# A change to a kernel

A Trainium2 kernel in raw Bass. Each change is traced through the code before it is run; then its result is given, and at the end why.

## The inputs

From the reference program:

~~~python
D_MODEL = 1024
BATCH = 1
SEQ = 1024
DEPTH = 2
N_A = max(1, DEPTH // 2)
N_B = DEPTH - N_A
D_CONV = D_MODEL
CONV_K = 3
N_HEADS = 16
HEAD_DIM = D_MODEL // N_HEADS
D_ATTN = N_HEADS * HEAD_DIM
Q_BLOCK = 128
EPS = 1e-6
DEPTH_2 = 1
CHUNK = 64
POOL_WINDOWS = (2, 4, 8, 16)
N_POOL_GROUPS = len(POOL_WINDOWS)
POOL_GROUP_DIM = D_MODEL // 8
POOL_DIM = N_POOL_GROUPS * POOL_GROUP_DIM
N_HEADS_2 = 8
HEAD_DIM_2 = D_MODEL // 16
V_HEAD_DIM = 2 * HEAD_DIM_2
QK_DIM = N_HEADS_2 * 2 * HEAD_DIM_2
V_DIM = N_HEADS_2 * V_HEAD_DIM
IN_DIM = POOL_DIM + 2 * QK_DIM + V_DIM
D_FF = 4 * D_MODEL
N_BRANCHES = 2
_drawn_inputs = setup_inputs
def setup_inputs(seed=0):
    out = dict(first_inputs(seed))
    for name, value in second_inputs(seed + 1).items():
        if name != "x":
            out[name + "_2"] = value
    return out
def setup_inputs(seed=0):
    import zlib
    import numpy as np
    out = dict(_drawn_inputs(seed))
    spreads = {}
    factors = {'a_mod_b': 3.24,
     'a_norm_g': 3.092,
     'kv_mod_b': 8.0,
     'kv_norm_g': 8.0,
     'b_mod_b': 7.354,
     'b_norm_g': 8.0,
     'g_k_2': 3.519,
     'g_sub_2': 2.973,
     'b_gate_2': 8.0,
     'pool_scale_2': 3.918}
    for name, (base, spread) in spreads.items():
        noise = np.random.default_rng([zlib.crc32(name.encode()), seed]).standard_normal(out[name].shape)
        drawn = base * np.exp(spread * noise) if base else spread * noise
        out[name] = __import__('jax').numpy.asarray(drawn.astype(out[name].dtype))
    for name, factor in factors.items():
        out[name] = (out[name] * factor).astype(out[name].dtype)
    return out
~~~

## The kernel

This version passes the check below. Parts that the changes do not touch are left out, as marked.

~~~python
from contextlib import ExitStack
import numpy as np
import concourse.bass as bass
from concourse import mybir
F32 = mybir.dt.float32
F32R = mybir.dt.float32r
ALU = mybir.AluOpType
ACT = mybir.ActivationFunctionType
AX_X = mybir.AxisListType.X
ds = bass.ds
P = 128
D = 1024
S = 1024
KT = D // P
ST = S // P
HALF = 512
# ... lines 17 to 19 left out
HD = 64
# ... lines 21 to 23 left out
C_KV = C_AOUT + KT
C_QZ = C_KV + 2 * KT
C_BOUT = C_QZ + 2 * KT
# ... lines 27 to 33 left out
C_FF = C_WO + KT
# ... lines 35 to 46 left out
K_ID, K_TRI, K_BD, K_DIST, K_LAM = 0, 128, 256, 384, 384 + S
NC_ = K_LAM + 4 * HD
# ... lines 49 to 55 stand in the diff
_at = (1, 1, 1)
for _name, *_k in _USES:
# ... lines 58 to 65 left out
        self.eng, self.sem, self.n = eng, sem, 0
# ... lines 67 to 81 left out
def blocks_of(t, g):
    return range(4 * g, min(t + 1, 4 * g + 4))
GROUPS = np.cumsum([len(range(0, t + 1, 4)) for t in range(ST)]).tolist()
# ... lines 85 to 91 stand in the diff
    with ExitStack() as ctx:
        def sem(name):
# ... lines 94 to 100 stand in the diff
            return t
        X_AT = at[0]
        X = place("X", KT * S)
        HH = place("HH", KT * S, F32R)
        HL = place("HL", KT * S, F32R)
        WR0 = place("WR0", D)
# ... lines 107 to 119 stand in the diff
        NLAM = place("NLAM", 1)
        GQ8 = place("GQ8", 1)
        GS8 = place("GS8", 1)
        ATT0 = at[0]
        TMP = [place(f"TMP{i}", S + (0 if i in (2, 3) else PADW)) for i in range(5)]
        T = [t[:, 0:S] for t in TMP]
# ... lines 126 to 137 stand in the diff
        YPL = place("YPL", 4 * S, F32R, r)
        MXH = place("MXH", 4 * S, F32R, r)
        MXL = place("MXL", 4 * S, F32R, r)
# ... lines 141 to 158 stand in the diff
        dQR, dKR, dVR = ([nc.alloc_sbuf_tensor_at(f"d{n}{i}", [P, S], F32, offset=a[i]) for i in range(2)]
                         for n, a in zip(("QR", "KR", "VR"), raw_at))
        dSQ, dRS, dP1 = (place("d" + n, S, F32, r) for n in ("SQ", "RS", "P1"))
# ... lines 162 to 166 left out
        PS = ctx.enter_context(nc.psum_tensor("PS", [P, 8 * HALF], F32))
        PAIR = [PS[:, p * S:(p + 1) * S] for p in range(4)]
        OSUM = (S + HALF, 2 * S + HALF)
        TB = 3 * S
# ... lines 171 to 182 stand in the diff
            return t[:, i * S:(i + 1) * S] if isinstance(i, int) else t[:, ds(i * S, S)]
        def col(t, i):
# ... lines 185 to 194 left out
        w_hi = sem("w_hi")
        w_lo = sem("w_lo")
        chunk_done = sem("chunk_done")
        free = [sem(f"free{p}") for p in range(3)]
# ... lines 199 to 219 left out
        kv_vh = sem("kv_vh")
        st_k = sem("st_k")
        st_v = sem("st_v")
        b_ld = sem("b_ld")
        b_sg = sem("b_sg")
# ... lines 225 to 231 stand in the diff
        b_atl = sem("b_atl")
        b_av = sem("b_av")
        b_o = sem("b_o")
        b_st = sem("b_st")
# ... lines 236 to 275 left out
        def _(sp):
# ... lines 277 to 306 left out
            sp.wait_ge(sq_added, 2 * KT)
            with sp.Fori(0, KT) as i:
# ... lines 309 to 322 stand in the diff
                    if k >= 4:
# ... lines 324 to 330 stand in the diff
            load_w(C_QZ + 3)
# ... lines 332 to 338 stand in the diff
            attention_b(0, 0, first=True)
# ... lines 340 to 349 stand in the diff
                load_w(c + (C_BOUT + 2))
            with sp.Fori(0, 4) as c:
                load_w(c + (C_POOL + 2))
            with sp.Fori(0, KT // 2) as i:
                for m in range(2):
# ... lines 355 to 357 left out
                    sp.dma_start(row(g_a, 2 * i + m), T[2]).then_inc(ga_st, 16)
# ... lines 359 to 411 left out
        def _(pe):
# ... lines 413 to 418 left out
            def step(c, slot, pair, RH, RL, k, nk=KT):
                if k == 0:
                    pe.wait_ge(w_hi, c + 1)
                    pe.wait_ge(w_lo, c + 1)
                b = slice(k * P, (k + 1) * P)
                last = mm3(pair * S, WH[slot][:, b], WL[slot][:, b], RH, RL, k, k == 0, k == nk - 1)
                if k == nk - 1:
                    last.then_inc(chunk_done, 1)
# ... lines 427 to 457 left out
            for k in range(KT):
                pe.wait_ge(sq, k + 1)
                for h in (HALF, 0) if k == KT - 1 else (0, HALF):
                    last = pe.matmul(PS[:, 2 * S + h:2 * S + h + HALF], ONES[:, :], T[2 + k % 2][:, h:h + HALF],
# ... lines 462 to 478 left out
            def kv_chunks(i, first=False):
                def turn_values():
                    pe.wait_ge(free[0], i + (u[0] + 1))
                    pe.wait_ge(free[2], i + u[2])
                    for t in range(ST):
                        b = slice(t * P, (t + 1) * P)
                        last = pe.transpose(PS[:, 2 * S + t * P:2 * S + (t + 1) * P], VST[:, b], IDF[:, :])
# ... lines 486 to 488 left out
                else:
                    chunk(2 * i + C_KV, 0, 0, i + u[0])
                    pe.wait_ge(free[1], i + u[1])
                    for k in range(KT):
                        if k == 2:
                            turn_values()
                        step(2 * i + (C_KV + 1), 1, 1, HH, HL, k)
# ... lines 496 to 508 stand in the diff
                if t == 1:
                    parts = [parts[i] for i in (0, 3, 4, 5, 1, 2)]
                for i, (kb, v, a) in enumerate(parts):
                    r = 1 if kb == t else 0
                    last = pe.matmul(PS[:, OB + (2 * n + r) * P:OB + (2 * n + 2) * P], v[:, kb * P:(kb + 1) * P],
                                     a[:, (2 * kb + r) * P:(2 * kb + 2) * P], start=(i == 0), stop=(i == len(parts) - 1))
                return last
            def next_chunk(c, slot, name, k):
                if k == 0:
                    pe.wait_ge(free[0], USED["bout" if name == "y" else name][0])
                pe.wait_ge(f_lo, FILL[name] + k + 1)
                step(c, slot, 0, HH, HL, k)
# ... lines 521 to 577 stand in the diff
                    attention_b(2 * i + (1 + m), 1 - m)
            attention_b(KT - 1, 1, fill=False)
# ... lines 580 to 594 left out
            for g in range(4):
# ... lines 596 to 601 left out
                last = mm3((g % 2) * S, WH[cg % 2][:, b], WL[cg % 2][:, b], MXH, MXL, g, True, True)
# ... lines 603 to 632 left out
                def turn(s, g):
                    if s < 0 and first or g >= len(GROUP_BLOCKS[s % ST]):
                        return
                    pe.wait_ge(d_a, ST * j + (s + 1))
                    if not (first and s == 0 and g == 0):
                        pe.wait_ge(d_atl, NG * j + (group_index(s) + g))
                    for n, kb in enumerate(blocks_of(s % ST, g)):
                        last = pe.transpose(PS[:, TB + n * P:TB + (n + 1) * P], dP0[s % 2][:, kb * P:(kb + 1) * P], IDF[:, :])
                    last.then_inc(d_t, 1)
# ... lines 642 to 672 left out
                def steps(n):
                    nonlocal k
                    for _ in range(n if fill else 0):
                        c = k // KT
                        if k % KT == 0:
                            pe.wait_ge(free[0], used + (1 + c))
                        step(3 * j + (C_QKV2 + 3 + c), (C_QKV2 + 3 * par + 3 + c) % 2, 0, HH, HL, k % KT)
                        k += 1
# ... lines 681 to 735 left out
        def _(act):
# ... lines 737 to 752 left out
            def operand_hi(name, k, own):
                if k < KT - 2:
                    times = (1 + (k % 4 < 2)) * (name == "ab") + k // 4 + 1
                    act.wait_ge(back[k % 4], 16 * times)
                src = STG[name][k % 4] if k < KT - 2 else own[k % 2]
                act.activation(kt(HH, k), src[:, :], ACT.Identity).then_inc(f_hi, 1)
            def split_w1():
                act.wait_ge(ld_w, 32)
                act.activation(WH[1][:, :], WR0[:, :], ACT.Identity).then_inc(w_hi, 1)
            act.wait_ge(ld_cb, 16)
            act.activation(TP, CB, ACT.Sigmoid).then_inc(s_sig, 1)
# ... lines 764 to 769 stand in the diff
                    act.wait_ge(sq_added, k - 1)
# ... lines 771 to 776 left out
            with act.Fori(0, KT) as j:
                act.wait_ge(chunk_done, 4 * j + 2)
# ... lines 779 to 804 left out
            with act.Fori(0, KT) as i:
                act.wait_ge(chunk_done, 2 * i + (C_KV + 2))
# ... lines 807 to 814 stand in the diff
                split_w(2 * i + (C_KV + 3), 1)
            fill_hi("qz", 5 * KT)
            act.wait_ge(f_lo, FILL["qz"] + KT)
            act.wait_ge(chunk_done, C_QZ + 2)
            act.activation(bQH[0][:, :], PAIR[0], ACT.Identity).then_inc(b_qh, 1)
            split_w(C_QZ + 2, 0)
# ... lines 821 to 864 stand in the diff
                for m in range(2):
                    attention_b(2 * i + (1 + m), 1 - m)
# ... lines 867 to 956 left out
                def turned(s, g):
                    if s < 0 and first or g >= len(GROUP_BLOCKS[s % ST]):
                        return
                    bl = blocks_of(s % ST, g)
                    act.wait_ge(d_t, NG * j + (group_index(s) + g + 1))
                    if g == 0 and s % 2 == 0 and not (first and s < 4):
                        act.wait_ge(d_av, ST // 2 * j + s // 2 - 1)
                    act.activation(at_blocks(ATH[s // 2 % 2], s % 2, bl[0], bl[-1] + 1), turned_blocks(len(bl)),
                                   ACT.Identity).then_inc(d_ath, 1)
# ... lines 966 to 1054 left out
        def _(dve):
# ... lines 1056 to 1060 left out
            def low(dst, value, high):
                return dve.tensor_tensor(dst, value, high.bitcast(F32), ALU.subtract)
# ... lines 1063 to 1087 left out
            def operand_lo(name, k, own):
                dve.wait_ge(f_hi, FILL[name] + k + 1)
                src = STG[name][k % 4] if k < KT - 2 else own[k % 2]
                low(kt(HL, k), src[:, :], kt(HH, k)).then_inc(f_lo, 1)
# ... lines 1092 to 1094 left out
                if done:
                    ins.then_inc(mod_ready, 1)
# ... lines 1097 to 1103 stand in the diff
            dve.wait_ge(s_sig, 1)
            dve.tensor_tensor(CB, CB, TP, ALU.mult).then_inc(s_sc, 1)
            dve.wait_ge(s_sc, 1)
            def modulation(dst, weights):
                dve.tensor_tensor_reduce(out=weights, in0=weights, in1=CB, scale=1.0, scalar=0.0, op0=ALU.mult, op1=ALU.add,
                                         accum_out=dst).then_inc(mod_done, 1)
# ... lines 1110 to 1156 left out
            def new_residual(name, base, gate, added):
                links(dve.memset(T[1], 0.0))
                with dve.Fori(0, KT // 2) as i:
                    for m in range(2):
# ... lines 1161 to 1163 left out
                        if gate is None:
                            dve.tensor_tensor(x, PAIR[s], x, ALU.add).then_inc(free[s], 1)
                        else:
                            mul_add(x, PAIR[s], col(MOD, 2 * i + (gate + m)), x).then_inc(free[s], 1)
                        add_square(2 * i + (added + m), T[1], T[2 + m])
            new_residual("aout", C_AOUT, 2 * KT, KT)
            dve.wait_ge(mod_ready, 1)
# ... lines 1171 to 1177 stand in the diff
            dve.wait_ge(f_lo, FILL["qz"] + KT)
            for c in bC:
                links(dve.memset(c[:, S:S + 1], 1.0))
            def queries_lo(j, par):
                dve.wait_ge(b_qh, j + 1)
                low(bQL[par][:, :], PAIR[0], bQH[par][:, :]).then_inc(free[0], 1)
            def gate(j, par):
                pair = 1 if isinstance(j, int) and j == 0 else 0
                dve.wait_ge(b_sg, j + 1)
                dve.tensor_tensor(bZS[par][:, :], PAIR[pair], bZS[par][:, :], ALU.mult).then_inc(free[pair], 1)
            queries_lo(0, 0)
# ... lines 1189 to 1230 stand in the diff
                for m in range(2):
                    attention_b(2 * i + (1 + m), 1 - m)
# ... lines 1233 to 1258 left out
            for g, w in enumerate(POOL_W):
# ... lines 1260 to 1262 left out
                while sh < w:
                    dst = TMP[1] if cur is not TMP[1] else TMP[0]
# ... lines 1265 to 1306 left out
                def turned(s, g):
                    if s < 0 and first or g >= len(GROUP_BLOCKS[s % ST]):
                        return
                    bl = blocks_of(s % ST, g)
                    dve.wait_ge(d_ath, NG * j + (group_index(s) + g + 1))
                    b = (s % 2, bl[0], bl[-1] + 1)
                    low(at_blocks(ATL[s // 2 % 2], *b), turned_blocks(len(bl)), at_blocks(ATH[s // 2 % 2], *b)).then_inc(d_atl, 1)
                def outputs(s):
                    if s % 2 == 0 or s < 0 and first:
                        return
                    o = OB + s // 2 % 2 * 2 * P
                    t = s % ST
                    dve.wait_ge(d_av, ST // 2 * j + (s + 1) // 2)
                    if s == 1 and not first:
                        dve.wait_ge(d_st, 16 * j)
                    dve.tensor_copy(dOT[par if s >= 0 else nxt][:, (t - 1) * P:(t + 1) * P], PS[:, o:o + 2 * P]).then_inc(d_o, 1)
# ... lines 1323 to 1377 left out
            for n in range(KT):
                s = n % 2
                gate, part = T[n % 2], T[2 + n % 2]
# ... lines 1381 to 1406 left out
        def _(pool):
            def split_w(c, slot):
                pool.wait_ge(w_hi, c + 1)
                pool.tensor_tensor(WL[slot][:, :], WR0[:, :], WH[slot][:, :].bitcast(F32), ALU.subtract).then_inc(w_lo, 1)
            last = C_QZ + 3
            with pool.Fori(0, last // 2) as i:
                for m in range(2):
# ... lines 1414 to 1433 stand in the diff
                        split_w(2 * i + (first + m), (first + m) % 2)
                if (last - first) % 2:
                    split_w(last - 1, (last - 1) % 2)
            def halve_bias(par):
                pool.tensor_scalar(dBIAS[par][:, :], dBIAS[1 - par][:, :], 0.5, None, ALU.mult).then_inc(d_bias, 1)
# ... lines 1439 to 1462 left out
def kernel(**inputs):
# ... lines 1464 to 1466 left out
    ain, kv, qz = _chunks(f["a_w_in"][0]), _chunks(f["w_kv"]), _chunks(f["b_w_qz"][0])
    win, gate = _chunks(f["w_in_2"][0]), _chunks(f["w_gate_2"][0])
# ... lines 1469 to 1497 left out
    two = lambda v: np.concatenate([v, v])
    cols = {
        "mod_b": np.concatenate([f["a_mod_b"][0], f["kv_mod_b"], f["b_mod_b"][0]]),
        "a_g": f["a_norm_g"], "kv_g": f["kv_norm_g"], "b_g": f["b_norm_g"], "conv": f["a_conv_w"][0],
        "final_g": f["final_norm_g"], "mix_g": f["g_mix_2"], "pool_scale": f["pool_scale_2"],
        "gq": two(f["g_q_2"][0]), "gk": two(f["g_k_2"][0]), "gsub": f["g_sub_2"], "b_gate": f["b_gate_2"],
        "ffn_g": f["g_ffn_2"],
# ... lines 1505 to 1528 left out
~~~

## The check

Each version is built for the chip and then run in the instruction-level simulator with its race detector on. The run must end, and the outputs must be finite and agree with the reference within bounds. A version can fail by a data race, a semaphore race, a deadlock, NaN or inf, wrong values, a read of memory that it has not written, or a refusal by the build. The simulator fills memory that was never written with NaN and refuses most reads of bytes that still belong to an earlier tile. The race detector takes semaphore waits and drains, with what follows from them, as order. Queue order serves between TensorE's matmuls and transposes, except in the row-tile case below; on another engine it does not order a compute instruction's write after an earlier compute instruction's read, whatever the distance. It also counts as data races, when nothing orders them, two engines on one PSUM bank and 32-partition quadrant, reads included; two matmuls from different row tiles of one tiling mode into one bank and quadrant; and two Pool instructions in which different Q7 cores both read or both write the same 16 partitions, the cores being counted from each operand's start partition. A wait on an engine's compute instruction covers its earlier compute instructions. Most reads of SBUF or PSUM bytes last written under another tensor's name are refused, padding included.

## Change 1, to the kernel above

~~~diff
--- before.py
+++ after.py
@@ -49,7 +49,7 @@
 POOL_W = (2, 4, 8, 16)
 PADW = 16
 LAMBDA_INIT = 0.2
-_USES = (("ain", 16, 16, 0), ("aout", 4, 4, 0), ("kv", 8, 8, 8), ("qz", 15, 65, 64),
+_USES = (("ain", 16, 16, 0), ("aout", 4, 4, 0), ("kv", 8, 8, 8), ("qz", 1, 65, 64),
          ("bout", 4, 4, 0), ("pool", 2, 2, 0), ("ga", 4, 4, 0), ("gp", 8, 8, 0),
          ("qkv2", 24, 64, 0), ("ab", 4, 4, 0), ("wo", 4, 4, 0), ("ff", 32, 32, 0))
 USED = {}
@@ -85,7 +85,13 @@
 NG = GROUPS[-1]
 D_STEPS = (0, 3, 3, 2, 3, 5, 3, 5)
 GROUP_BLOCKS = [[blocks_of(t, g) for g in range(1 + t // 4)] for t in range(ST)]
-B_STEPS = (1, 2, 2, 1, 1, 1, 0, 0) * 2
+B_FILL = ((2, 3, 2, 1, 0), (5, 0, 3, 0, 0), (4, 0, 2, 1, 1), (5, 2, 4, 0, 0),
+          (6, 2, 3, 2, 0), (8, 3, 4, 0, 0), (9, 0, 0, 4, 5), (8, 4, 3, 0, 0))
+B_HALF = {2: 0, 4: 1, 6: 2, 7: 3}
+NB = 2 * NG
+def pair_group(t, h, g=0):
+    t0 = t % ST
+    return NB * ((t - t0) // ST) + 2 * (GROUPS[t0] - len(GROUP_BLOCKS[t0])) + h * len(GROUP_BLOCKS[t0]) + g
 def group_index(s):
     return NG * (s // ST) + (GROUPS[s % ST - 1] if s % ST else 0)
 def block_kernel(nc, xt, cb, vecs, consts, mods, wst, out):
@@ -94,7 +100,7 @@
             return ctx.enter_context(nc.semaphore(name))
         at = [nc.sbuf_base]
         def place(name, cols, dt=F32, where=at):
-            where[0] = (where[0] + 31) // 32 * 32
+            where[0] = (where[0] + 127) // 128 * 128
             t = nc.alloc_sbuf_tensor_at(name, [P, cols], dt, offset=where[0])
             where[0] += cols * 4
             assert where[0] <= nc.sbuf_usable_end, (name, where[0] - nc.sbuf_usable_end)
@@ -107,13 +113,15 @@
         WH = [place(f"WH{i}", D, F32R) for i in range(2)]
         WL = [place(f"WL{i}", D, F32R) for i in range(2)]
         VEC = place("VEC", NV)
-        at[0] = (at[0] + 31) // 32 * 32
+        at[0] = (at[0] + 127) // 128 * 128
         MOD_AT = at[0]
         MOD = place("MOD", N_MODS)
         COEF = place("COEF", 4 * KT + 32)
         IDF = place("IDF", P)
         IDR = place("IDR", P, F32R)
         TRIR = place("TRIR", P, F32R)
+        IDRS = place("IDRS", P, F32R)
+        TRIRS = place("TRIRS", P, F32R)
         ONES = place("ONES", P)
         SM = place("SM", 16)
         EPSC = place("EPSC", 1)
@@ -126,12 +134,13 @@
         TP = TMP[4][:, PADW:]
         SCR0 = at[0]
         CB = T[1]
-        MRAW = nc.alloc_sbuf_tensor_at("MRAW", [P, 2 * KT * D], F32, offset=(SCR0 + 31) // 32 * 32)
+        MRAW = nc.alloc_sbuf_tensor_at("MRAW", [P, 2 * KT * D], F32, offset=(SCR0 + 127) // 128 * 128)
         MR = T[0]
         GH = place("GH", KT * S, F32R)
         GL = place("GL", KT * S, F32R)
         r = [SCR0]
-        KSH, KSL, VSH, VSL = (place(n, S, F32R, r) for n in ("KSH", "KSL", "VSH", "VSL"))
+        KSH, KSL = (place(n, S, F32R, r) for n in ("KSH", "KSL"))
+        VS = place("VS", 2 * S, F32R, r)
         VST = place("VST", S, F32, r)
         r = [SCR0]
         YPH = place("YPH", 4 * S, F32R, r)
@@ -141,18 +150,20 @@
         r = [ATT0]
         bQH, bQL = ([place(f"b{n}{i}", S, F32R, r) for i in range(2)] for n in ("QH", "QL"))
         bZS = [place(f"bZS{i}", S, F32, r) for i in range(2)]
-        bKH, bKL, bVH, bVL = ([place(f"b{n}{i}", S, F32R, r) for i in range(2)] for n in ("KH", "KL", "VH", "VL"))
+        bKH, bKL = ([place(f"b{n}{i}", S, F32R, r) for i in range(2)] for n in ("KH", "KL"))
+        bV = [place(f"bV{i}", 2 * S, F32R, r) for i in range(2)]
         bC = [place(f"bC{i}", S + 8, F32, r) for i in range(2)]
-        bB = [place(f"bB{i}", S, F32, r) for i in range(4)]
-        XAT = (X_AT + 31) // 32 * 32
+        bB = [[place(f"bB{i}{h}", S, F32, r) for h in range(2)] for i in range(2)]
+        bOT = place("bOT", 2 * P, F32, r)
+        XAT = (X_AT + 127) // 128 * 128
         ATH = [nc.alloc_sbuf_tensor_at(f"ATH{i}", [P, 2 * S], F32R, offset=XAT + 8 * S * i) for i in range(2)]
         ATL = [nc.alloc_sbuf_tensor_at(f"ATL{i}", [P, 2 * S], F32R, offset=XAT + 8 * S * (2 + i)) for i in range(2)]
         r = [ATT0]
-        slots = (ATT0 + 31) // 32 * 32
+        slots = (ATT0 + 127) // 128 * 128
         STG = {name: [nc.alloc_sbuf_tensor_at(f"STG{name}{i}", [P, S], F32, offset=slots + 4 * S * n)
-                      for i, n in enumerate(places)] for name, places in (("y", (6, 8, 10, 12)), ("ab", (0, 2, 4, 6)))}
+                      for i, n in enumerate(places)] for name, places in (("y", (6, 8, 10, 11)), ("ab", (0, 2, 4, 6)))}
         r = [ATT0]
-        ATT = (ATT0 + 31) // 32 * 32
+        ATT = (ATT0 + 127) // 128 * 128
         dQH, dQL, dKH, dKL, dVH, dVL = ([place(f"d{n}{i}", S, F32R, r) for i in range(2)]
                                         for n in ("QH", "QL", "KH", "KL", "VH", "VL"))
         raw_at = [[ATT + (2 * n + i) * 4 * S for i in range(2)] for n in (1, 3, 5)]
@@ -171,12 +182,19 @@
         OB = 3 * S + HALF
         def scratch(name):
             return nc.dram_tensor(name, [KT, P, S], F32, kind="Internal").ap()
-        k_hi, k_lo, v_hi, v_lo = (scratch(n) for n in ("k_hi", "k_lo", "v_hi", "v_lo"))
+        k_hi, k_lo = (scratch(n) for n in ("k_hi", "k_lo"))
+        v_hl = nc.dram_tensor("v_hl", [KT, P, 2 * S], F32, kind="Internal").ap()
         y_b, m_p, g_a, y_d, x_b, x_d = (scratch(n) for n in ("y_b", "m_p", "g_a", "y_d", "x_b", "x_d"))
         def at_blocks(t, r, lo, hi):
             return t[:, :].rearrange("p (k r q) -> p k r q", r=2, q=P)[:, lo:hi, r, :]
-        def turned_blocks(n):
-            return PS[:, TB:TB + n * P].rearrange("p (k q) -> p k q", q=P)
+        def turned_blocks(n, base=TB):
+            return PS[:, base:base + n * P].rearrange("p (k q) -> p k q", q=P)
+        def turn_bank(t, h, g, single):
+            return TB if single or pair_group(t, h, g) % 2 == 0 else HALF
+        def value_weights(V, kb, h):
+            return V[:, (2 * kb + h) * P:(2 * kb + h + 1) * P]
+        def value_part(n):
+            return VS[:, :].rearrange("p (a l d) -> p a l d", l=2, d=HD)[:, :, n, :]
         def row(t, i):
             return t[i] if isinstance(i, int) else t[ds(i, 1)].rearrange("a p c -> (a p) c")
         def kt(t, i):
@@ -225,7 +243,11 @@
         b_qh = sem("b_qh")
         b_s = sem("b_s")
         b_c = sem("b_c")
-        b_scan = sem("b_scan")
+        b_dn = sem("b_dn")
+        b_dh = sem("b_dh")
+        b_df = sem("b_df")
+        b_oc = sem("b_oc")
+        b_os = sem("b_os")
         b_a = sem("b_a")
         b_t = sem("b_t")
         b_ath = sem("b_ath")
@@ -309,14 +331,13 @@
                 load_w(2 * i + (C_KV + 3))
                 sp.dma_start(row(x_b, i), kt(X, i)).then_inc(st_x, 16)
                 sp.wait_ge(free[2], i + (USED["kv"][2] + 1))
-                sp.dma_start(row(v_hi, i), VSH[:, :].bitcast(F32)).then_inc(st_v, 16)
-                sp.dma_start(row(v_lo, i), VSL[:, :].bitcast(F32)).then_inc(st_v, 16)
+                sp.dma_start(row(v_hl, i), VS[:, :].bitcast(F32)).then_inc(st_v, 16)
                 load_w(2 * i + (C_KV + 4))
                 sp.wait_ge(free[1], i + (USED["kv"][1] + 1))
                 sp.dma_start(row(k_hi, i), KSH[:, :].bitcast(F32)).then_inc(st_k, 16)
                 sp.dma_start(row(k_lo, i), KSL[:, :].bitcast(F32)).then_inc(st_k, 16)
             sp.wait_ge(st_k, KT * 32 + 32)
-            sp.wait_ge(st_v, KT * 32 + 32)
+            sp.wait_ge(st_v, KT * 16 + 16)
             sp.wait_ge(st_x, KT * 16)
             def operand_back(src, name):
                 for k in range(KT - 2):
@@ -324,7 +345,7 @@
                         sp.wait_ge(f_lo, FILL[name] + k - 3)
                     sp.dma_start(STG[name][k % 4][:, :], src[k]).then_inc(back[k % 4], 16)
             def load_kv(j, par):
-                for src, dst in ((k_hi, bKH), (k_lo, bKL), (v_hi, bVH), (v_lo, bVL)):
+                for src, dst in ((k_hi, bKH), (k_lo, bKL), (v_hl, bV)):
                     sp.dma_start(dst[par][:, :].bitcast(F32), row(src, j)).then_inc(b_ld, 16)
             sp.wait_ge(f_lo, FILL["qz"] + KT)
             load_kv(0, 0)
@@ -332,7 +353,7 @@
             def attention_b(j, par, first=False):
                 load_w(2 * j + (C_QZ + 4))
                 if not first:
-                    sp.wait_ge(b_o, ST * j)
+                    sp.wait_ge(b_o, ST // 2 * j)
                     sp.dma_start(row(y_b, j - 1), bZS[1 - par][:, :]).then_inc(b_st, 16)
                 load_kv(j + 1, 1 - par)
                 load_w(2 * j + (C_QZ + 5))
@@ -340,10 +361,10 @@
             with sp.Fori(0, (KT - 2) // 2) as i:
                 for m in range(2):
                     attention_b(2 * i + (1 + m), 1 - m)
-            sp.wait_ge(b_o, ST * (KT - 1))
+            sp.wait_ge(b_o, ST // 2 * (KT - 1))
             sp.wait_ge(b_st, 16 * (KT - 2))
             operand_back(y_b, "y")
-            sp.wait_ge(b_o, ST * KT)
+            sp.wait_ge(b_o, ST // 2 * KT)
             for k in range(KT):
                 sp.dma_start(kt(X, k), x_b[k]).then_inc(ld_xr, 16)
             with sp.Fori(0, KT) as c:
@@ -496,13 +517,6 @@
             kv_chunks(0, first=True)
             with pe.Fori(1, KT) as i:
                 kv_chunks(i)
-            def score_parts(base, rows, q, n, QH, QL, KH, KL, open_bank=None):
-                for l, rr, a in ((QH, KH, True), (QH, KL, False), (QL, KH, False)):
-                    for c0 in range(0, n, HALF):
-                        w = min(HALF, n - c0)
-                        last = pe.matmul(PS[:, base + c0:base + c0 + w], l[rows, q], rr[rows, c0:c0 + w], start=a,
-                                         stop=(l is QL and c0 != open_bank))
-                return last
             def value_sum(t, n, VH, VL):
                 h, l = ATH[n], ATL[n]
                 parts = [(kb, v, a) for kb in (0, t, *range(1, t)) for v, a in ((VH, h), (VH, l), (VL, h))]
@@ -521,57 +535,103 @@
             u = USED["qz"]
             two_chunks(C_QZ, (0, 1), (0, 1), (u[0] + 1, u[1] - 1), (f_lo, FILL["qz"]))
             def attention_b(j, par, fill=True, first=False):
-                def turn(s, g):
-                    if s < 0 and first or g >= len(GROUP_BLOCKS[s % ST]):
+                def turn(t, h):
+                    if t < 0 and first:
                         return
-                    pe.wait_ge(b_a, 2 * ST * j + (s + 1))
-                    if not (first and s == 0 and g == 0):
-                        pe.wait_ge(b_atl, 2 * NG * j + (group_index(s) + g))
-                    for n, kb in enumerate(blocks_of(s % ST, g)):
-                        last = pe.transpose(PS[:, TB + n * P:TB + (n + 1) * P], bB[s % 4][:, kb * P:(kb + 1) * P], IDF[:, :])
-                    last.then_inc(b_t, 1)
-                def scores(s):
-                    h, t = s // ST, s % ST
-                    base = (1 + s % 2) * S
-                    pe.wait_ge(free[1 + s % 2], ST * j + (u[1 + s % 2] + s // 2))
-                    score_parts(base, slice(h * HD, (h + 1) * HD), slice(t * P, (t + 1) * P), (t + 1) * P,
-                                bQH[par], bQL[par], bKH[par], bKL[par], open_bank=t * P // HALF * HALF)
-                    pe.matmul(PS[:, base + t * P:base + (t + 1) * P], IDR[:, :], TRIR[:, :],
-                              start=False, stop=True).then_inc(b_s, 1)
-                def values(s):
-                    if s % 2 == 0 or s < 0 and first:
+                    pe.wait_ge(b_a, 2 * ST * j + (2 * t + h + 1))
+                    for g in range(len(GROUP_BLOCKS[t % ST])):
+                        before = pair_group(t, h, g) - (1 if fill else 0)
+                        if not (first and before <= 0):
+                            pe.wait_ge(b_atl, NB * j + before)
+                        base = turn_bank(t, h, g, not fill)
+                        for n, kb in enumerate(blocks_of(t % ST, g)):
+                            last = pe.transpose(PS[:, base + n * P:base + (n + 1) * P],
+                                                bB[t % 2][h][:, kb * P:(kb + 1) * P], IDF[:, :])
+                        last.then_inc(b_t, 1)
+                def scores(t):
+                    n = (t + 1) * P
+                    q = slice(t * P, (t + 1) * P)
+                    diag = slice(t * P, (t + 1) * P)
+                    for h in range(2):
+                        pe.wait_ge(free[1 + h], ST * j + (u[1 + h] + t))
+                    for i, (l, rr) in enumerate(((bQH, bKH), (bQH, bKL), (bQL, bKH))):
+                        for c0 in range(0, n, HALF):
+                            w = min(HALF, n - c0)
+                            for h in range(2):
+                                rows, base = slice(h * HD, (h + 1) * HD), (1 + h) * S
+                                pe.matmul(PS[:, base + c0:base + c0 + w], l[par][rows, q], rr[par][rows, c0:c0 + w],
+                                          start=i == 0, stop=i == 2 and c0 + w < n)
+                    for ident, tri in ((IDR, TRIR), (IDRS, TRIRS)):
+                        for h in range(2):
+                            rows, base = slice(h * HD, (h + 1) * HD), (1 + h) * S
+                            last = pe.matmul(PS[:, base + t * P:base + (t + 1) * P], ident[rows, :], tri[rows, :],
+                                             start=False, stop=ident is IDRS)
+                            if ident is IDRS:
+                                last.then_inc(b_s, 1)
+                def values(t, h):
+                    if t < 0 and first:
                         return
-                    if not (first and s < 4):
-                        pe.wait_ge(b_o, ST * j + (s + 1) // 2 - 2)
-                    pe.wait_ge(b_atl, 2 * NG * j + group_index(s + 1))
-                    v = par if s >= 0 else 1 - par
-                    value_sum(s % ST, s // 2 % 2, bVH[v], bVL[v]).then_inc(b_av, 1)
-                pe.wait_ge(free[0], (u[0] + 2) if first else 2 * j + (u[0] + 1))
-                pe.wait_ge(b_ld, 64 * j + 64)
+                    if not (first and t < 2):
+                        pe.wait_ge(b_os, ST * j + (t - 1))
+                    pe.wait_ge(b_atl, NB * j + pair_group(t, h, len(GROUP_BLOCKS[t % ST])))
+                    V, t = bV[par if t >= 0 else 1 - par], t % ST
+                    o = OB + 2 * h * P
+                    for i, kb in enumerate((0, t, *range(1, t))):
+                        r = 1 if kb == t else 0
+                        for a in (ATH[h], ATL[h]):
+                            last = pe.matmul(PS[:, o + r * P:o + 2 * P], value_weights(V, kb, h),
+                                             a[:, (2 * kb + r) * P:(2 * kb + 2) * P],
+                                             start=i == 0 and a is ATH[h], stop=i == t and a is ATL[h])
+                    last.then_inc(b_av, 1)
+                if first:
+                    pe.wait_ge(free[0], u[0] + 2)
+                else:
+                    pe.wait_ge(b_df, 4 * j)
+                pe.wait_ge(b_ld, 48 * j + 48)
                 k = 0
                 def steps(n):
                     nonlocal k
                     for _ in range(n if fill else 0):
-                        if k % KT == 0:
-                            pe.wait_ge(free[0], 2 * j + (u[0] + 2 + k // KT))
-                        step(2 * j + (C_QZ + 2 + k // KT), k // KT, 0, HH, HL, k % KT)
+                        half, i = k // (3 * KT), k % (3 * KT)
+                        ci, c0, kb = half // 2, half % 2 * HALF, i // 3
+                        c = 2 * j + (C_QZ + 2 + ci)
+                        if i == 0:
+                            if not (first and half == 0):
+                                pe.wait_ge(b_df, 4 * j + half)
+                            if c0 == 0:
+                                pe.wait_ge(w_hi, c + 1)
+                                pe.wait_ge(w_lo, c + 1)
+                        l, rr = ((WH, HH), (WH, HL), (WL, HH))[i % 3]
+                        last = pe.matmul(PS[:, 0:HALF], l[ci][:, kb * P:(kb + 1) * P],
+                                         rr[:, kb * S + c0:kb * S + c0 + HALF], start=i == 0, stop=i == 3 * KT - 1)
+                        if i == 3 * KT - 1:
+                            last.then_inc(chunk_done if c0 else b_dn, 1)
                         k += 1
-                for s in range(2 * ST):
-                    scores(s)
-                    steps(B_STEPS[s] // 2)
-                    turn(s - 3, 0)
-                    if not fill and 6 <= s < 5 + KT:
-                        next_chunk(C_BOUT, 0, "y", s - 6)
-                    steps(B_STEPS[s] - B_STEPS[s] // 2)
-                    values(s - 4)
-                    turn(s - 3, 1)
+                for t in range(ST):
+                    a, b, c, d, e = B_FILL[t]
+                    scores(t)
+                    steps(a)
+                    turn(t - 1, 0)
+                    steps(b)
+                    turn(t - 1, 1)
+                    if not fill and t >= 3:
+                        if t == 3:
+                            pe.wait_ge(b_df, 4 * (KT - 1))
+                        next_chunk(C_BOUT, 0, "y", t - 3)
+                    steps(c)
+                    if t % 2 == 0:
+                        values(t - 1, 0)
+                        steps(d)
+                        values(t - 1, 1)
+                    steps(e)
                 if fill:
                     return
-                for s in range(2 * ST, 2 * ST + 4):
-                    values(s - 4)
-                    if s < 2 * ST + 3:
-                        turn(s - 3, 0)
-                        turn(s - 3, 1)
+                turn(ST - 1, 0)
+                turn(ST - 1, 1)
+                next_chunk(C_BOUT, 0, "y", 5)
+                next_chunk(C_BOUT, 0, "y", 6)
+                values(ST - 1, 0)
+                values(ST - 1, 1)
             attention_b(0, 0, first=True)
             with pe.Fori(0, (KT - 2) // 2) as i:
                 for m in range(2):
@@ -764,6 +824,10 @@
             act.wait_ge(ld_c, 48)
             act.activation(IDR[:, :], IDF[:, :], ACT.Identity)
             act.activation(TRIR[:, :], T[0][:, 0:P], ACT.Identity)
+            for h in range(2):
+                rows, other = slice(h * HD, (h + 1) * HD), slice((1 - h) * HD, (2 - h) * HD)
+                act.activation(IDRS[rows, :], IDF[other, :], ACT.Identity)
+                act.activation(TRIRS[rows, :], T[0][other, 0:P], ACT.Identity)
             for k in range(KT):
                 act.wait_ge(ld_x[k // 2], 16)
                 if k >= 2:
@@ -807,8 +871,8 @@
                 act.activation(VST[:, :], PAIR[0], ACT.Identity).then_inc(free[0], 1)
                 split_w(2 * i + (C_KV + 2), 0)
                 act.wait_ge(kv_t, i + 1)
-                act.wait_ge(st_v, 32 * i + 32)
-                act.activation(VSH[:, :], PAIR[2], ACT.Identity).then_inc(kv_vh, 1)
+                act.wait_ge(st_v, 16 * i + 16)
+                act.activation(value_part(0), PAIR[2].rearrange("p (a d) -> p a d", d=HD), ACT.Identity).then_inc(kv_vh, 1)
                 act.wait_ge(chunk_done, 2 * i + (C_KV + 3))
                 act.wait_ge(st_k, 32 * i + 32)
                 act.activation(KSH[:, :], PAIR[1], ACT.Identity).then_inc(kv_kh, 1)
@@ -821,44 +885,67 @@
             act.wait_ge(chunk_done, C_QZ + 3)
             act.activation(bZS[0][:, :], PAIR[1], ACT.Sigmoid).then_inc(b_sg, 1)
             def attention_b(j, par, fill=True, first=False):
-                def turned(s, g):
-                    if s < 0 and first or g >= len(GROUP_BLOCKS[s % ST]):
+                def turned(t, h):
+                    if t < 0 and first:
                         return
-                    bl = blocks_of(s % ST, g)
-                    act.wait_ge(b_t, 2 * NG * j + (group_index(s) + g + 1))
-                    if g == 0 and s % 2 == 0 and not (first and s < 4):
-                        act.wait_ge(b_av, ST * j + s // 2 - 1)
-                    act.activation(at_blocks(ATH[s // 2 % 2], s % 2, bl[0], bl[-1] + 1), turned_blocks(len(bl)),
-                                   ACT.Identity).then_inc(b_ath, 1)
-                for s in range(2 * ST):
-                    n = (s % ST + 1) * P
-                    src = PS[:, (1 + s % 2) * S:(1 + s % 2) * S + n]
-                    act.wait_ge(b_s, 2 * ST * j + (s + 1))
-                    if not (first and s < 2):
-                        act.wait_ge(b_a, 2 * ST * j + (s - 1))
-                    act.activation(bC[s % 2][:, S - n:S], src, ACT.Sigmoid, scale=-HD ** -0.5).then_inc(b_c, 1)
-                    turned(s - 3, 0)
-                    act.activation(bB[s % 4][:, 0:n], src, ACT.Sigmoid, scale=HD ** -0.5).then_inc(free[1 + s % 2], 1)
-                    turned(s - 3, 1)
-                    if not fill and 5 <= s < 4 + KT:
-                        operand_hi("y", s - 5, bZS)
-                    if fill and s == 1:
+                    if t % 2 == 0 and not (first and t < 2):
+                        act.wait_ge(b_av, ST * j + (t - 1 + h))
+                    for g in range(len(GROUP_BLOCKS[t % ST])):
+                        bl = blocks_of(t % ST, g)
+                        act.wait_ge(b_t, NB * j + (pair_group(t, h, g) + 1))
+                        act.activation(at_blocks(ATH[h], t % 2, bl[0], bl[-1] + 1),
+                                       turned_blocks(len(bl), turn_bank(t, h, g, not fill)), ACT.Identity).then_inc(b_ath, 1)
+                def weigh(t, h):
+                    n = (t + 1) * P
+                    src = PS[:, (1 + h) * S:(1 + h) * S + n]
+                    act.wait_ge(b_s, 2 * ST * j + (2 * t + h + 1))
+                    act.activation(bB[t % 2][h][:, 0:n], src, ACT.Sigmoid, scale=HD ** -0.5)
+                    act.activation(src, src, ACT.Sigmoid, scale=-HD ** -0.5).then_inc(b_c, 1)
+                def lower(t, h):
+                    if t < 0 and first:
+                        return
+                    act.wait_ge(b_av, ST * j + (t + 1))
+                    if not (first and t < 2):
+                        act.wait_ge(b_o, ST // 2 * j + (t - 1) // 2)
+                    rows, other = slice(h * HD, (h + 1) * HD), slice((1 - h) * HD, (2 - h) * HD)
+                    act.activation(bOT[rows, :], PS[other, OB + 2 * h * P:OB + 2 * (h + 1) * P], ACT.Identity).then_inc(b_oc, 1)
+                def evict(i):
+                    cols = slice(i % 2 * HALF, (i % 2 + 1) * HALF)
+                    if i % 2 == 0:
+                        act.wait_ge(b_dn, 2 * j + (i // 2 + 1))
+                    else:
+                        act.wait_ge(chunk_done, 2 * j + (C_QZ + 4 + i // 2))
+                    if i < 2:
+                        act.activation(bQH[1 - par][:, cols], PS[:, 0:HALF], ACT.Identity).then_inc(b_dh, 1)
+                    else:
+                        if i == 2 and not first:
+                            act.wait_ge(b_st, 16 * j)
+                        act.activation(bZS[1 - par][:, cols], PS[:, 0:HALF], ACT.Sigmoid).then_inc(b_dh, 1)
+                for t in range(ST):
+                    weigh(t, 0)
+                    if fill and t == 6:
+                        evict(2)
+                    turned(t - 1, 0)
+                    weigh(t, 1)
+                    turned(t - 1, 1)
+                    if fill and t == 1:
                         split_w(2 * j + (C_QZ + 3), 1)
-                    if fill and s == 5:
-                        act.wait_ge(chunk_done, 2 * j + (C_QZ + 4))
-                        act.activation(bQH[1 - par][:, :], PAIR[0], ACT.Identity).then_inc(b_qh, 1)
-                    if fill and s == 9:
+                    if fill and t == 5:
                         split_w(2 * j + (C_QZ + 4), 0)
-                    if fill and s == 13:
-                        act.wait_ge(chunk_done, 2 * j + (C_QZ + 5))
-                        if not first:
-                            act.wait_ge(b_st, 16 * j)
-                        act.activation(bZS[1 - par][:, :], PAIR[0], ACT.Sigmoid).then_inc(b_sg, 1)
+                    if not fill and t >= 2:
+                        operand_hi("y", t - 2, bZS)
+                    if t % 2 == 0:
+                        lower(t - 1, 0)
+                        lower(t - 1, 1)
+                    if fill and t in (2, 4, 7):
+                        evict(B_HALF[t])
                 if not fill:
-                    for s in range(2 * ST - 3, 2 * ST):
-                        turned(s, 0)
-                        turned(s, 1)
-                    act.wait_ge(b_o, ST * KT)
+                    turned(ST - 1, 0)
+                    turned(ST - 1, 1)
+                    operand_hi("y", 6, bZS)
+                    lower(ST - 1, 0)
+                    lower(ST - 1, 1)
+                    act.wait_ge(b_o, ST // 2 * KT)
                     operand_hi("y", KT - 1, bZS)
             attention_b(0, 0, first=True)
             with act.Fori(0, (KT - 2) // 2) as i:
@@ -1097,7 +1184,7 @@
             dve.memset(ONES[:, :], 1.0).then_inc(chunk_done, 1)
             dve.memset(EPSC[:, :], EPS).then_inc(free[0], 1)
             dve.memset(GQ8[:, :], 0.0).then_inc(st_k, 32)
-            dve.memset(GS8[:, :], 0.0).then_inc(st_v, 32)
+            dve.memset(GS8[:, :], 0.0).then_inc(st_v, 16)
             dve.memset(NLAM[:, :], 0.0).then_inc(free[1], 1)
             dve.memset(TMP[4][:, 0:PADW], 0.0).then_inc(free[2], 1)
             dve.memset(SM[:, :], 0.0).then_inc(s_const, 1)
@@ -1171,7 +1258,7 @@
             fill_lo("kv", 2, lambda k: col(COEF, KT + k), 3 * KT)
             with dve.Fori(0, KT) as i:
                 dve.wait_ge(kv_vh, i + 1)
-                low(VSL[:, :], PAIR[2], VSH[:, :]).then_inc(free[2], 1)
+                low(value_part(1), PAIR[2].rearrange("p (a d) -> p a d", d=HD), value_part(0)).then_inc(free[2], 1)
                 dve.wait_ge(kv_kh, i + 1)
                 low(KSL[:, :], PAIR[1], KSH[:, :]).then_inc(free[1], 1)
             fill_lo("qz", 2, lambda k: col(COEF, 2 * KT + k), 5 * KT)
@@ -1189,42 +1276,58 @@
             gate(0, 0)
             dve.wait_ge(free[1], USED["qz"][1])
             def attention_b(j, par, fill=True, first=False):
-                def turned(s, g):
-                    if s < 0 and first or g >= len(GROUP_BLOCKS[s % ST]):
+                def turned(t, h):
+                    if t < 0 and first:
                         return
-                    bl = blocks_of(s % ST, g)
-                    dve.wait_ge(b_ath, 2 * NG * j + (group_index(s) + g + 1))
-                    b = (s % 2, bl[0], bl[-1] + 1)
-                    low(at_blocks(ATL[s // 2 % 2], *b), turned_blocks(len(bl)), at_blocks(ATH[s // 2 % 2], *b)).then_inc(b_atl, 1)
-                def outputs(s):
-                    if s % 2 == 0 or s < 0 and first:
+                    for g in range(len(GROUP_BLOCKS[t % ST])):
+                        bl = blocks_of(t % ST, g)
+                        dve.wait_ge(b_ath, NB * j + (pair_group(t, h, g) + 1))
+                        b = (t % 2, bl[0], bl[-1] + 1)
+                        low(at_blocks(ATL[h], *b), turned_blocks(len(bl), turn_bank(t, h, g, not fill)),
+                            at_blocks(ATH[h], *b)).then_inc(b_atl, 1)
+                def left(t, h):
+                    n = (t + 1) * P
+                    dve.wait_ge(b_c, 2 * ST * j + (2 * t + h + 1))
+                    if not (first and t == 0):
+                        dve.wait_ge(b_a, 2 * ST * j + (2 * t + h - 1))
+                    c = PS[:, (1 + h) * S:(1 + h) * S + n][:, ::-1]
+                    dve.tensor_tensor_scan(bC[h][:, S - n:S][:, ::-1], c, EPSC[:, 0:1].broadcast_to([P, n]), 1.0,
+                                           ALU.mult, ALU.bypass).then_inc(free[1 + h], 1)
+                def outputs(t, h):
+                    if t < 0 and first:
                         return
-                    h, t = s % (2 * ST) // ST, s % ST
-                    rows, b = slice(h * HD, (h + 1) * HD), slice((t - 1) * P, (t + 1) * P)
-                    y = bZS[par if s >= 0 else 1 - par][rows, b]
-                    o = OB + s // 2 % 2 * 2 * P
-                    dve.wait_ge(b_av, ST * j + (s + 1) // 2)
-                    dve.tensor_tensor(y, PS[rows, o:o + 2 * P], y, ALU.mult).then_inc(b_o, 1)
-                for s in range(2 * ST):
-                    n = (s % ST + 1) * P
-                    dve.wait_ge(b_c, 2 * ST * j + (s + 1))
-                    c = bC[s % 2][:, S - n:S]
-                    dve.tensor_tensor_scan(c[:, ::-1], c[:, ::-1], c[:, ::-1], 1.0, ALU.mult, ALU.bypass).then_inc(b_scan, 1)
-                    turned(s - 3, 0)
-                    outputs(s - 4)
-                    turned(s - 3, 1)
-                    if not fill and 5 <= s < 4 + KT:
-                        operand_lo("y", s - 5, bZS)
-                    if fill and s == 5:
-                        queries_lo(j + 1, 1 - par)
-                    if fill and s == 13:
-                        gate(j + 1, 1 - par)
+                    rows = slice(h * HD, (h + 1) * HD)
+                    dve.wait_ge(b_oc, ST * j + (t + 1))
+                    dve.tensor_tensor(bOT[rows, :], PS[rows, OB + 2 * h * P:OB + 2 * (h + 1) * P], bOT[rows, :],
+                                      ALU.add).then_inc(b_os, 1)
+                def evict(i):
+                    cols = slice(i % 2 * HALF, (i % 2 + 1) * HALF)
+                    dve.wait_ge(b_dh, 4 * j + (i + 1))
+                    if i < 2:
+                        low(bQL[1 - par][:, cols], PS[:, 0:HALF], bQH[1 - par][:, cols]).then_inc(b_df, 1)
+                    else:
+                        z = bZS[1 - par][:, cols]
+                        dve.tensor_tensor(z, PS[:, 0:HALF], z, ALU.mult).then_inc(b_df, 1)
+                for t in range(ST):
+                    left(t, 0)
+                    if fill and t == 6:
+                        evict(2)
+                    turned(t - 1, 0)
+                    left(t, 1)
+                    turned(t - 1, 1)
+                    if not fill and t >= 2:
+                        operand_lo("y", t - 2, bZS)
+                    if t % 2 == 0:
+                        outputs(t - 1, 0)
+                        outputs(t - 1, 1)
+                    if fill and t in (2, 4, 7):
+                        evict(B_HALF[t])
                 if not fill:
-                    for s in range(2 * ST, 2 * ST + 4):
-                        outputs(s - 4)
-                        if s < 2 * ST + 3:
-                            turned(s - 3, 0)
-                            turned(s - 3, 1)
+                    turned(ST - 1, 0)
+                    turned(ST - 1, 1)
+                    operand_lo("y", 6, bZS)
+                    outputs(ST - 1, 0)
+                    outputs(ST - 1, 1)
                     operand_lo("y", KT - 1, bZS)
             attention_b(0, 0, first=True)
             with dve.Fori(0, (KT - 2) // 2) as i:
@@ -1414,20 +1517,37 @@
                     split_w(2 * i + m, m)
             split_w(last - 1, (last - 1) % 2)
             u = USED["qz"]
-            def attention_b(j, fill):
-                for s in range(2 * ST):
-                    n = (s % ST + 1) * P
-                    pool.wait_ge(b_scan, 2 * ST * j + (s + 1))
-                    pool.wait_ge(free[1 + s % 2], ST * j + (u[1 + s % 2] + s // 2 + 1))
-                    b = bB[s % 4][:, 0:n]
-                    pool.tensor_tensor(b, b, bC[s % 2][:, S - n + 1:S + 1], ALU.mult).then_inc(b_a, 1)
-                    if fill and s == 1:
+            def attention_b(j, par, fill=True, first=False):
+                def gated(t):
+                    if t < 0 and first:
+                        return
+                    b = slice((t % ST - 1) * P, (t % ST + 1) * P)
+                    y = bZS[par if t >= 0 else 1 - par][:, b]
+                    pool.wait_ge(b_os, ST * j + (t + 1))
+                    pool.tensor_tensor(y, bOT[:, :], y, ALU.mult).then_inc(b_o, 1)
+                if first:
+                    pool.wait_ge(free[1], u[1])
+                for t in range(ST):
+                    n = (t + 1) * P
+                    for h in range(2):
+                        pool.wait_ge(free[1 + h], ST * j + (u[1 + h] + t + 1))
+                        b = bB[t % 2][h][:, 0:n]
+                        pool.tensor_tensor(b, b, bC[h][:, S - n + 1:S + 1], ALU.mult).then_inc(b_a, 1)
+                    if t == 2 and not first:
+                        pool.wait_ge(b_df, 4 * j)
+                    if t % 2 == 0:
+                        gated(t - 1)
+                    if fill and t == 1:
                         split_w(2 * j + (C_QZ + 3), 1)
-                    if fill and s == 9:
+                    if fill and t == 5:
                         split_w(2 * j + (C_QZ + 4), 0)
-            with pool.Fori(0, KT - 1) as j:
-                attention_b(j, True)
-            attention_b(KT - 1, False)
+                if not fill:
+                    gated(ST - 1)
+            attention_b(0, 0, first=True)
+            with pool.Fori(0, (KT - 2) // 2) as i:
+                for m in range(2):
+                    attention_b(2 * i + (1 + m), 1 - m)
+            attention_b(KT - 1, 1, fill=False)
             def splits(first, last):
                 with pool.Fori(0, (last - first) // 2) as i:
                     for m in range(2):
~~~

### Trace

1. The diff, in order.
 - `_USES`: "qz" pair 0 goes from 15 to 1. `B_FILL`, `B_HALF`, `NB = 2 * NG` and `pair_group` are new.
 - Placement is rounded to 128 bytes. `IDRS`, `TRIRS`, `bOT` are new tiles; `VS` and `bV` merge high and low values; `bB` is indexed [t%2][h]; the "y" slots become (6, 8, 10, 11).
 - DRAM `v_hl` replaces two tensors; `turn_bank`, `value_weights`, `value_part` are new. Semaphores `b_dn`, `b_dh`, `b_df`, `b_oc`, `b_os` are new and `b_scan` is gone.
 - SP: `st_v` steps by 16, `b_ld` by 48 per head pair, `b_o` by `ST // 2`.
 - PE: attention goes by t with both heads, row tiles of 64, filler in bank 0, transposes in bank 6 or bank 1, values in bank 7.
 - ACT: `weigh` now writes a sigmoid back into PSUM; `lower` and `evict` are new. DVE: the scan reads PSUM; `outputs` adds halves. Pool: the product and `gated`.

2. Counts of groups. GROUPS sums 1,1,1,1,2,2,2,2, so NG = 12 and NB = 24, which is even, so the parity in `turn_bank` is the same for every j. PE waits `b_atl` for `pair_group - 1` with two banks in play, which frees the bank of two groups ago. With `fill=False` everything sits in TB and the wait is for all earlier groups. PE, ACT and DVE pass the same flag for t = -1 as well. Consistent.

3. Value store. `value_part(n)` addresses column a*128 + n*64, a = 0..15, so `VS` is 2048 wide and both halves are written before the store. `value_weights` takes (2*kb+h)*128: 64 high columns, then 64 low. Output rows 0-63 hold the high part and 64-127 the low part; `lower` moves the half on the `other` rows and `outputs` adds the half on `rows`. The sum comes out right for both heads. The initial `st_v` increment 16 and `16 * i + 16` agree with one DMA per trip, and SP's end wait 16*8+16 too.

4. Do row tiles meet in one bank? Head h uses rows h into base (1+h)*S: banks 2-3 for head 0, banks 4-5 for head 1. The mask uses `ident[rows, :]` with the same rows and base. IDR gives the mask's output rows h, IDRS the other rows, so the whole triangle is added, and each bank sees one row tile. ACT fills IDRS and TRIRS from IDF and T[0] next to IDR, whose inputs are covered by `ld_c`. No conflict here.

5. Bank 7. `lower` for t = 1 waits `b_av` >= 2, both heads' values; `outputs` waits `b_oc` >= 2, both `lower` copies. PE's next values wait `b_os` ST*j + (t-1): at t = 3, 2. PE, ACT and DVE are therefore in turn on the bank.

6. Bank 0. PE's half ends in `b_dn` or `chunk_done`; ACT's `evict` increments `b_dh`, DVE's waits 4j+i+1 and increments `b_df`; PE waits 4j+half before the next. Bank 1 belongs to transposes, so no sharing. In the last trip `next_chunk` waits `b_df` >= 28 and the transposes leave bank 1.

7. SBUF reuse. `bC[h]`: DVE waits `b_a` 2t+h-1, which is Pool's count after (t-1, h). `bB[t%2][h]`: ACT waits `b_s` of t, which PE posts after turn(t-2, h), and that waited for Pool's product. `bOT`: ACT waits `b_o` (t-1)//2, which at t = 3 is 1, Pool's first `gated`. "y" slots 6, 8, 10, 11 are bKH0, bKL0 and bV0's two halves; the last trip uses par 1. All closed by the quoted waits.

8. PSUM of the scores. `scores` waits `free[1 + h]`, which DVE's `left` posts after its scan has read the bank. `left` waits `b_c`. The scan has one PSUM input and EPSC from SBUF, a legal pair, since the Trainium skill on PSUM allows VectorE one tensor input from there. ACT's PSUM output is fp32, which that page also allows.

9. Inside `weigh`, on one engine:
 `act.activation(bB[t % 2][h][:, 0:n], src, ACT.Sigmoid, scale=HD ** -0.5)`
 `act.activation(src, src, ACT.Sigmoid, scale=-HD ** -0.5).then_inc(b_c, 1)`
 At t = 0, h = 0, src is PS[:, 1024:1152]. The first instruction reads these 128 columns; the second overwrites them. Is the write ordered after the read? The first instruction carries no increment, no `act.wait_ge` or drain lies between, and the only wait is `b_s`, before both. The order is ACT's queue alone. The check states that on an engine other than TensorE queue order does not order a write after an earlier read, whatever the distance. The Trainium skill on ScalarE also says back-to-back ACTIVATEs overlap by about 93 ns, so completion is not implied by issue.
 Could another engine's chain give the order? `b_c` is posted by the second instruction, too late. None exists.
 In the old code both sigmoids only read src and wrote bC and bB, so no such pair existed. At t = 7, n = 1024, the pair covers two whole banks; it repeats for 16 pairs in each of 8 trips, on every schedule.

10. The same question at other new same-engine neighbours. DVE's `left` writes bC, which DVE does not read, and `outputs` writes bOT, which DVE reads only in place. Pool's `gated` is in place in bZS, and `b` products are in place in bB. ACT's `lower` writes bOT, which ACT does not read. These pairs hold no uncovered write after read.

11. Weighing. Counts, banks, slots and values come out consistent in steps 2 to 8. The one fault is the in-place sigmoid of step 9, certain on every schedule and met at the first score tile of the first trip. The values would probably still be right, yet the detector should report two accesses to the same PSUM bytes that nothing orders. The forecast is a data race.

Verdict before the run: it fails with a data race (chance of passing: 22 in 100).

### Result

The version passed the check. It also gave the right result on a Trainium2 chip.

## Why change 1 passed

A near version failed with a data race:

~~~text
RaceCondition: Serialization hazard (Pool instruction with Q7 core 4 reading SBUF partitions 64-79 then Pool instruction with Q7 core 0 reading SBUF partitions 64-79): the earlier instruction is Pool instruction #99 and engine Pool is only synchronized with Pool instructions through #96 when the current instruction issues; two Q7 cores both reading, or both writing, the same 16 SBUF partitions at the same time can corrupt data and hang the Pool engine (seen on trn2 hardware). Make the Pool engine wait for the earlier instruction's completion before it issues the current one.
Earlier instruction:
[cut]
~~~

From that version to this one (the hunks that bear on the fault; 4 others are left out):

~~~diff
--- before.py
+++ after.py
@@ -1519,11 +1519,11 @@
             u = USED["qz"]
             def attention_b(j, par, fill=True, first=False):
-                def gated(t, h):
+                def gated(t):
                     if t < 0 and first:
                         return
-                    rows, b = slice(h * HD, (h + 1) * HD), slice((t % ST - 1) * P, (t % ST + 1) * P)
-                    y = bZS[par if t >= 0 else 1 - par][rows, b]
-                    pool.wait_ge(b_os, ST * j + (t + h))
-                    pool.tensor_tensor(y, bOT[rows, :], y, ALU.mult).then_inc(b_o, 1)
+                    b = slice((t % ST - 1) * P, (t % ST + 1) * P)
+                    y = bZS[par if t >= 0 else 1 - par][:, b]
+                    pool.wait_ge(b_os, ST * j + (t + 1))
+                    pool.tensor_tensor(y, bOT[:, :], y, ALU.mult).then_inc(b_o, 1)
                 if first:
                     pool.wait_ge(free[1], u[1])
@@ -1537,6 +1537,5 @@
                         pool.wait_ge(b_df, 4 * j)
                     if t % 2 == 0:
-                        gated(t - 1, 0)
-                        gated(t - 1, 1)
+                        gated(t - 1)
                     if fill and t == 1:
                         split_w(2 * j + (C_QZ + 3), 1)
@@ -1544,6 +1543,5 @@
                         split_w(2 * j + (C_QZ + 4), 0)
                 if not fill:
-                    gated(ST - 1, 0)
-                    gated(ST - 1, 1)
+                    gated(ST - 1)
             attention_b(0, 0, first=True)
             with pool.Fori(0, (KT - 2) // 2) as i:
~~~

The near version broke at Pool's new gating step. In this version `gated` multiplies `bOT[:, :]` into `y`, a slice of all 128 partitions of `bZS`, so its operands start at partition 0 like those of Pool's other product, `pool.tensor_tensor(b, b, bC[h][:, S - n + 1:S + 1], ALU.mult)`. Q7 core k then handles the same 16 partitions in both, and no two cores meet.

The near version called `gated(t, h)` once per head on `rows`. For h = 1 the operands start at partition 64, so core 0 takes partitions 64-79, which core 4 takes in any full-height instruction. The message names just that: core 4 reading 64-79 in Pool #99, then core 0 reading them, with Pool synchronized only through #96. The earlier instruction is likely a full-height `b` product, since `gated(t, 0)` covers 64 partitions and does not reach core 4; the later one is likely `gated(t, 1)`. The `b_os` wait did not cover #99. The operands being different tensors is no protection.

The deciding rule comes from the check and the message: two Q7 cores reading the same 16 partitions without a wait is a hazard, cores being counted from the operand's start partition.

The trace in hindsight. The forecast was wrong at step 9. It took `act.activation(src, src, ACT.Sigmoid, scale=-HD ** -0.5)` after the `bB` activation as a certain race, from the printed sentence on writes after earlier reads. The detector reported nothing for this pair, and the chip result was right. Why the detector accepts it is not shown by any run. On the hardware side, the ScalarE page's 93 ns overlap does not show an overtaking: the PSUM page calls the ScalarE queue strict FIFO, and both instructions stream `src` in the same order at one element per cycle, so the second likely cannot write an element before the first has read it. Step 9 used that overlap only to say that completion is not implied by issue.

Step 10 looked at `gated` only for bytes written after a read. It never compared start partitions across Pool instructions, though `bOT[:, :]` and `b = bB[t % 2][h][:, 0:n]` show that all start at 0. The counts in steps 2 to 8 recount correctly. Step 7 is incomplete on the "y" slots: in the last trip `values(-1, h)` still reads `bV[0]`, and what closes that reuse is a wait the step does not quote, SP's `sp.wait_ge(b_o, ST // 2 * (KT - 1))` before `operand_back(y_b, "y")`.

To carry over. When a change adds a Pool instruction beside others, compare the operands' start partitions and work out which Q7 core takes which 16 partitions; where a half-height operand starting at 64 and an earlier full-height Pool operand are both read or both written and nothing orders the two instructions yet, Pool needs a wait or an explicit drain that covers the earlier one.
